# A change to a kernel

A Trainium2 kernel in raw Bass. Each change is traced through the code before it is run; then its result is given, and at the end why.

## The inputs

From the reference program:

~~~python
D_MODEL = 1024
BATCH = 1
SEQ = 512
DEPTH = 1
PLE_DIM = 256
HEAD_DIM = 64
MOBA_HEADS = 8
MOBA_BLOCK = 256
MOBA_TOPK = 3
MOBA_Q_CHUNK = 32
NSA_HEADS = 8
NSA_KV_GROUPS = 2
NSA_HPG = NSA_HEADS // NSA_KV_GROUPS
NSA_CMP_LEN = 32
NSA_CMP_STRIDE = 16
NSA_CMP_HIDDEN = 2 * HEAD_DIM
NSA_SEL_BLOCK = 64
NSA_SEL_TOPN = 16
NSA_WINDOW = 512
NSA_Q_CHUNK = 64
WIN_Q_BLOCK = 128
REL_BUCKETS = 32
REL_MAX_DIST = 128
N_ATTN_HEADS = MOBA_HEADS + NSA_HEADS
MOBA_WIDTH = MOBA_HEADS * HEAD_DIM
NSA_WIDTH = NSA_HEADS * HEAD_DIM
NSA_KV_WIDTH = NSA_KV_GROUPS * HEAD_DIM
NSA_GATE_COLS = 3 * NSA_HEADS
MERGE_COLS = 2 * D_MODEL
IN_SIZES = (MOBA_WIDTH, MOBA_WIDTH, MOBA_WIDTH, NSA_WIDTH) + (NSA_KV_WIDTH,) * 6 + (NSA_GATE_COLS, MERGE_COLS)
IN_COLS = 3 * MOBA_WIDTH + NSA_WIDTH + 6 * NSA_KV_WIDTH + NSA_GATE_COLS + MERGE_COLS
D_FF = 128 * (-(-8 * D_MODEL // (3 * 128)))
CONV_W = 3
RMS_EPS = 1e-6
SCALE = HEAD_DIM ** -0.5
kernel_name = 'hybrid_moba_nsa_convffn_ple'
~~~

The reference program's inputs, by name, type and shape:

~~~text
x: float32 [1, 512, 1024]
p: float32 [1, 1, 512, 256]
rel_bias: float32 [16, 32]
attn_norm: float32 [1, 1024]
w_in: float32 [1, 1024, 4888]
moba_q_gain: float32 [1, 64]
moba_k_gain: float32 [1, 64]
nsa_q_gain: float32 [1, 64]
nsa_k_gain: float32 [1, 3, 64]
cmp_pos_k: float32 [1, 32, 64]
cmp_w1_k: float32 [1, 2048, 128]
cmp_w2_k: float32 [1, 128, 64]
cmp_pos_v: float32 [1, 32, 64]
cmp_w1_v: float32 [1, 2048, 128]
cmp_w2_v: float32 [1, 128, 64]
w_br_moba: float32 [1, 512, 1024]
w_br_nsa: float32 [1, 512, 1024]
w_o: float32 [1, 1024, 1024]
ffn_norm: float32 [1, 1024]
w_up: float32 [1, 1024, 5632]
conv_w: float32 [1, 3, 5632]
conv_b: float32 [1, 5632]
w_down: float32 [1, 2816, 1024]
w_ple_gate: float32 [1, 1024, 1024]
w_ple: float32 [1, 256, 1024]
~~~

## The kernel

This version passes the check below. Parts that the changes do not touch are left out, as marked.

~~~python
import itertools
from contextlib import ExitStack
import numpy as np
import concourse.bass as bass
from concourse import mybir
ALU = mybir.AluOpType
ACT = mybir.ActivationFunctionType
F32 = mybir.dt.float32
F32R = mybir.dt.float32r
I32 = mybir.dt.int32
AX = mybir.AxisListType.X
P = 128
S, D, DH = 512, 1024, 64
# ... lines 14 to 52 left out
def layer(nc, A, out):
# ... lines 54 to 121 left out
        w, row, stop = PROJ[t]
# ... lines 123 to 153 left out
    TAIL = [(k, slice(0, S)) for k in range(7)] + [(7, slice(0, 256)), (7, slice(256, 512))]
# ... lines 155 to 165 left out
    w1_d = [A["cmp_w1_k"].rearrange("l (c p) h -> p (l c) h", p=P), A["cmp_w1_v"].rearrange("l (c p) h -> p (l c) h", p=P)]
# ... lines 167 to 170 left out
    with ExitStack() as ctx:
        def sem(n):
            return ctx.enter_context(nc.semaphore(n))
        R = ctx.enter_context(nc.sbuf_tensor("split_arena", [P, 16384], F32R))
        F = ctx.enter_context(nc.sbuf_tensor("plain_arena", [P, 14272], F32))
# ... lines 176 to 179 left out
        PS = ctx.enter_context(nc.psum_tensor("banks", [P, 8, 512], F32))
        def r3(o, a, b, arena=R):
            return arena[:, o:o + a * b].rearrange("p (a b) -> p a b", a=a)
        def f3(o, a, b):
            return F[:, o:o + a * b].rearrange("p (a b) -> p a b", a=a)
# ... lines 185 to 189 left out
        V = AF[:, 8192:10240].rearrange("p (s t c) -> p s t c", s=4, t=NT)
        VC = AF[:, 10240:10496].rearrange("p (g c) -> p g c", g=2)
        QQ = [r3(o, 2, S, AR) for o in (0, 1024, 2048)]
        Kh = AR[:, 3072:5120].rearrange("p (s e q) -> p s e q", s=2, e=2)
        Kl = AR[:, 5120:7168].rearrange("p (s e q) -> p s e q", s=2, e=2)
        KC = r3(7168, 2, 64, AR)
        KCh, KCl = KC[:, :, 0:32], KC[:, :, 32:64]
        yTh, yTl = r3(0, KT, S), r3(4096, KT, S)
        h2h, h2l = r3(0, KT, S), r3(4096, KT, S)
        W2h, W2l = r3(8192, RING, 512), r3(12288, RING, 512)
        mTh, mTl = r3(0, KT, S, L), r3(4096, KT, S, L)
        pTh, pTl = r3(20480, 2, S, L), r3(21504, 2, S, L)
        gTh, gTl = r3(0, NF, S, L), r3(NF * S, NF, S, L)
        raw = f3(0, KT, CW)
        graw = f3(3072, KT, P)
        strip = F[:, 4096:6144].rearrange("p (s e c) -> p s e c", s=2, e=2)
        prob = f3(6144, 4, S)
        xnat = f3(4096, NT, D)
        tcmp = f3(6144, 4, S)
        qkv = f3(8192, NT, CW)
        sq = F[:, 9728:10752].rearrange("p (t c) -> p t c", t=NT)
        qn = F[:, 9728:11776].rearrange("p (t v c) -> p t v c", t=NT, v=4)
# ... lines 212 to 218 stand in the diff
        rows = f3(9216, 3, P)
        ytmp = f3(8192, 7, S)
        raw2 = f3(0, RING, 512)
        x1T = f3(4096, KT, S)
        xs = F[:, 8192:9216]
        gb = f3(9216, 2, S)
        ga = f3(10240, 4, S)
        spare = F[:, 12288:12800]
        sumsq = F[:, 12288:12800]
        xg = F[:, 9216:10240]
        sqt = f3(8192, 4, S)
        rdiag = F[:, 9216:9728]
        rbc = F[:, 9728:10240]
        hst = f3(10240, 2, S)
        ppst = [F[:, o:o + S] for o in (11264, 11776, 8192, 8704)]
        ya, yl = f3(8192, 2, S), f3(10240, 2, S)
        x2n = f3(8192, NT, D)
        thb = f3(4096, 4, S)
        ppb = f3(6144, 4, S)
        ident = F[:, 12800:12928]
        cst = F[:, 12928:13168]
        gsig = F[:, 13168:13264].rearrange("p (t c) -> p t c", t=NT)
# ... lines 241 to 244 left out
        hid = F[:, 13728:13852]
        sqt2 = f3(13728, 2, 256)
        kcn = F[:, 13852:13852 + 256].rearrange("p (g c) -> p g c", g=2)
        w2c = F[:, 14108:14236].rearrange("p (v c) -> p v c", v=2)
        neg8 = st[:, 100:102]
        mneg, rsum = st[:, 0:4], st[:, 4:8]
        rsum_c, mneg_c = st[:, 104:112], st[:, 112:120]
        ssx = st[:, 16:20]
        ss = st[:, 20:36]
        s_k = st[:, 36:38]
        CONVB, POSK, POSV, GQ, CONVW = 16, 60, 76, 92, 98
        x_in = [sem(f"x_in{i}") for i in range(NT)]
        const_in, rbt_in, w2c_in = sem("const_in"), sem("rbt_in"), sem("w2c_in")
        raw0_in = [sem("raw0_in0"), sem("raw0_in1")]
        raw_in = [sem(f"raw_in{k}") for k in range(KT)]
        graw_in = sem("graw_in")
        strip_in = [sem("strip_in0"), sem("strip_in1")]
        skew_out = sem("skew_out")
        w1k_in = sem("w1k_in")
        y_out, g_out = sem("y_out"), sem("g_out")
        y_in = sem("y_in")
        pool_const = sem("pool_const")
        rtab_done = sem("rtab_done")
        x_sq = sem("x_sq")
        h_nat = sem("h_nat")
# ... lines 270 to 275 stand in the diff
        w_hi, w_lo = sem("w_hi"), [sem("w_lo_even"), sem("w_lo_odd")]
        g_hi, g_lo = sem("g_hi"), [sem("g_lo_first"), sem("g_lo_second")]
        w_used, gate_filled = sem("w_used"), sem("gate_filled")
        dup_pool, dup_act = sem("dup_pool"), sem("dup_act")
        qkv_done = sem("qkv_done")
        sq_done, ss_done = sem("sq_done"), sem("ss_done")
        guess_done, root_done = sem("guess_done"), sem("root_done")
        norm_done = sem("norm_done")
        vec_hi, vec_lo = sem("vec_hi"), sem("vec_lo")
        v_done = sem("v_done")
        gate_tanh = sem("gate_tanh")
        gsig_tanh = sem("gsig_tanh")
        tcmp_a, tcmp_b = sem("tcmp_a"), sem("tcmp_b")
        bp_done = sem("bp_done")
        strip_c_clear, strip_c_done, ones_again = sem("strip_c_clear"), sem("strip_c_done"), sem("ones_again")
        vc_done = sem("vc_done")
        hid_done = sem("hid_done")
        kcn_done = sem("kcn_done")
        kc_hi, kc_lo = sem("kc_hi"), sem("kc_lo")
        score, biased, exped = sem("score"), sem("biased"), sem("exped")
        rinv, scaled, scaled_cmp = sem("rinv"), sem("scaled"), sem("scaled_cmp")
        turned, pt_done = sem("turned"), sem("pt_done")
        pv_done = sem("pv_done")
# ... lines 299 to 357 left out
            if n < 4:
                return n % 2, e
            return (n - 4) // 2, (0 if br == "slc" else 1)
        def vslot(n):
            return n if n < 4 else (n - 4) // 2
        def qslot(n):
            return 2 if n == NPAIR - 1 else n % 2
        def vec_groups(w):
            n = w - 1
            if w == 6:
                return [(0, 2, "q", qslot(5), GQ + 2), (2, 4, "q", qslot(7), GQ + 2)]
            if n < 4:
                return [(0, 2, "q", qslot(n), GQ), (2, 4, "k", n % 2, GQ + 1)]
            return [(0, 2, "q", qslot(n), GQ + 2), (2, 3, "k", (n - 4) // 2, GQ + 4), (3, 4, "k", (n - 4) // 2, GQ + 5)]
        def x_again(tt):
            if tt < 2:
                return x1T[:, :, (2 + tt) * P:(3 + tt) * P]
            return (xs if tt == 2 else xg).rearrange("p (k c) -> p k c", k=KT)
        p_nat = x1T[:, :, 3 * P:4 * P]
        def tail_bank(k, cs):
            return k if cs.start == 0 else 0
        def x_bank(tt):
            return (4, 6, 4, 4)[tt]
        def up_bank(u):
            return 4 * ((u + 1) % 2)
        cmp_bank = {"hidden": 2, "out": 7, "turned": 5}
        def cmp_steps(t):
            return sum(s["br"] == "cmp" for s in STEPS[:t + 1])
        def cat(br):
            return {"cmp": 0, "slc": 1, "win": 2}[br]
        block = ctx.enter_context(nc.Block())
        @block.sync
        def _(sp):
            for tt in range(NT):
                sp.dma_start(xnat[:, tt, :], x_d[tt]).then_inc(x_in[tt], 16)
            def load_unit(w, kts):
                for kt in kts:
                    if w > 0:
                        wait_weights(sp, w - 1, kt)
                    if w <= 4:
                        n = w - 1
                        src = win[kt][:, 0:1536].rearrange("p (a c) -> p a c", a=3)[:, :, n * P:(n + 1) * P]
                        sp.dma_start(raw[:, kt, :].rearrange("p (a c) -> p a c", a=3), src).then_inc(raw_in[kt], 16)
                    else:
                        n = w - 5
                        if w == 6:
                            src = win[kt][:, C_NQ:C_NQ + 512].rearrange("p (a b c) -> p a b c", a=2, b=2)[:, :, 1, :]
                            sp.dma_start(raw[:, kt, 0:2 * P].rearrange("p (a c) -> p a c", a=2), src).then_inc(raw_in[kt], 16)
                        else:
                            sp.dma_start(raw[:, kt, 0:P], win[kt][:, C_NQ + n * P:C_NQ + (n + 1) * P]).then_inc(raw_in[kt], 16)
                            g = n // 2
# ... lines 409 to 419 left out
            def load_gate_weights(j):
                if j > 0:
                    sp.wait_ge(g_lo[0], j)
                    sp.wait_ge(g_lo[1], j)
                sp.dma_start(graw[:, :, :], A["w_in"].rearrange("l (k p) n -> p (l k) n", p=P)[
                    :, :, C_MG + j * P:C_MG + (j + 1) * P]).then_inc(graw_in, 16)
# ... lines 426 to 436 left out
                      (rows[POSV:POSV + 16, 0, :], A["cmp_pos_v"].rearrange("l (r a) c -> (l r) (a c)", a=2)),
                      (rows[:, 1, :], cw[0:P, :]), (rows[0:4, 2, :], cw[P:P + 4, :])]
            for dst, src in blocks:
                sp.dma_start(dst, src).then_inc(const_in, 16)
            def load_chunk(c):
                kind, a, kt = CHUNKS[c]
                if c >= RING:
                    sp.wait_ge(w2_lo, c - RING + 1)
                dst = raw2[:, c % RING, :]
                n0, n1 = a * 512, (a + 1) * 512
                src = {"bra": lambda: brm[kt][:, n0:n1], "brb": lambda: brn[kt][:, n0:n1], "wo": lambda: wo_d[kt][:, n0:n1],
                       "ple": lambda: pl_d[kt][:, n0:n1], "dn": lambda: dn_d[kt][:, n0:n1], "pg": lambda: pg_d[kt][:, n0:n1],
                       "up": lambda: up_d[kt][:, :, a * 256:(a + 1) * 256]}[kind]()
                if kind == "up":
                    dst = dst.rearrange("p (h c) -> p h c", h=2)
                sp.dma_start(dst, src).then_inc(raw2_in[c % RING], 16)
            wk = A["w_in"].rearrange("l (k p) n -> p (l k) n", p=P)
            for half in range(2):
                ks = slice(4 * half, 4 * half + 4)
                sp.dma_start(raw[:, ks, 0:256], wk[:, ks, C_KC:C_KC + 256]).then_inc(raw0_in[half], 16)
                sp.dma_start(raw[:, ks, 256:280], wk[:, ks, C_NG:C_NG + 24]).then_inc(raw0_in[half], 16)
            load_gate_weights(0)
# ... lines 459 to 466 stand in the diff
                width = part.shape[1]
# ... lines 468 to 477 stand in the diff
            load_unit(3, range(KT))
            load_gate_weights(3)
            for t in range(T):
                n, k = STEPS[t]["n"], STEPS[t]["k"]
                if k == 0 and n + 1 < NPAIR:
                    load_strips(n + 1)
                if n == NPAIR - 1 and k == 1:
                    wait_weights(sp, W_UNITS - 1, KT - 2)
                    wait_weights(sp, W_UNITS - 1, KT - 1)
                    for c in range(6):
                        load_chunk(c)
                if k == 4 and n > 0:
                    spill_y(n - 1)
                if n == NPAIR - 1 and k == 5:
                    sp.wait_ge(y_out, 16 * 7)
                    for m in range(7):
                        sp.dma_start(ytmp[:, m, :], y_d[m]).then_inc(y_in, 16)
                if t in SPLIT and SPLIT[t][0] + 1 < W_UNITS:
                    load_unit(SPLIT[t][0] + 1, SPLIT[t][1])
                for j, end in gate_end.items():
                    if t == end + 1:
                        spill_gate(j)
                if t in GSPLIT and GSPLIT[t] + 1 < NGATE:
                    load_gate_weights(GSPLIT[t] + 1)
# ... lines 502 to 517 left out
            sp.wait_ge(turned, T)
# ... lines 519 to 555 left out
            for i, (k, cs) in enumerate(TAIL):
                sp.wait_ge(o_done, i + 1)
                ng, tt = k // 4, k % 4
                part = slice(ng * 512 + cs.start, ng * 512 + cs.stop)
# ... lines 560 to 564 left out
        def _(pool):
            pool.memset(ident, 0.0).then_inc(pool_const, 1)
# ... lines 567 to 569 left out
            pool.affine_select(out=ident, in_=ident, compare_op=ALU.not_equal, fill=1.0, base=0,
# ... lines 571 to 606 left out
            def root(w, half, rounds):
                number = 2 * (w - 2) + half
                c = slice(8 * half, 8 * half + 8)
# ... lines 610 to 621 left out
                        pool.wait_ge(root_done, done + 4)
            pool.wait_ge(h_nat, 2 * NT)
            for kt in range(KT):
                pool.wait_ge(w_hi, kt + 1)
                pool.tensor_tensor(Wl[:, kt, 0:ucols(0)], raw[:, kt, 0:ucols(0)], Wh[:, kt, 0:ucols(0)].bitcast(F32), ALU.subtract).then_inc(w0_lo, 1)
            split_gate(0)
            pool.wait_ge(rbt_in, 16)
            pool.wait_ge(pool_const, 8)
            for b, (lo, hi) in enumerate(bucket_edges()):
                ins = pool.tensor_scalar(rtab[:, S - hi:S - lo], rbt[:, b:b + 1].broadcast_to([16, hi - lo]), -1.0, None, ALU.mult)
            ins.then_inc(rtab_done, 1)
            pool.wait_ge(cst_done, 1)
            for tt in range(2):
                pool.wait_ge(qkv_done, tt + 1)
                for a in range(2):
                    ins = pool.tensor_copy(qn[:, tt, :, a * DH:(a + 1) * DH], qkv[:, tt, 0:256].rearrange("p (v c) -> p v c", v=4))
            ins.then_inc(dup_pool, 1)
            split_unit(1, range(KT))
            split_gate(1)
            for kv in range(2):
                for g in range(2):
                    pool.wait_ge(tcmp_b, 2 * kv + g + 1)
# ... lines 644 to 650 stand in the diff
                        ins = pool.tensor_tensor(o[:, g, 8 * half:8 * half + 8, :], tk,
                                                 pos.unsqueeze(2).broadcast_to([P, 8, NCMP]), ALU.add)
                ins.then_inc(bp_done, 1)
            split_unit(2, range(KT))
            take_values(1)
            split_gate(2)
            def y_low(m):
                pool.wait_ge(yt_hi, m + 1)
                pool.tensor_tensor(yTl[:, m, :], ytmp[:, m, :], yTh[:, m, :].bitcast(F32), ALU.subtract).then_inc(yt_lo[0], 1)
            for t in range(T + 1):
                if t >= T - 1:
                    y_low(2 * (t - T + 1))
                if t >= 1:
                    scale(t - 1)
                if t == T:
                    break
                if t in SPLIT:
                    split_unit(*SPLIT[t])
                if t in VALUES and VALUES[t] != 6:
                    take_values(VALUES[t])
                if t in ROOT:
                    root(*ROOT[t])
# ... lines 673 to 698 left out
        def _(act):
# ... lines 700 to 707 left out
            def take_proj(w, tt):
                act.wait_ge(proj_filled, 4 * w + tt + 1)
                if w == 1:
                    act.wait_ge(dup_pool, 1)
                    act.wait_ge(dup_act, 1)
                    act.wait_ge(gsig_tanh, 1)
                if w > 1:
                    act.wait_ge(norm_done, 2 if w == 2 else norm_number(w - 1, tt))
                    if w < 7 and tt == 0:
                        act.wait_ge(v_done, w - 1)
                nc.scalar.activation(qkv[:, tt, 0:ucols(w)], PS[:, proj_bank(w, tt), 0:ucols(w)], ACT.Copy).then_inc(qkv_done, 1)
            def w_high(w, kts):
                for kt in kts:
                    wait_unit(act, w, kt)
                    nc.scalar.activation(Wh[:, kt, 0:ucols(w)], raw[:, kt, 0:ucols(w)], ACT.Copy).then_inc(w_hi, 1)
# ... lines 723 to 730 left out
            def squares(w):
                k = nvec(w)
                act.wait_ge(qkv_done, 4 * w + 4)
                act.wait_ge(cmp_hidden, 1)
                nc.scalar.activation(sq[:, :, 0:k * DH], qkv[:, :, 0:k * DH], ACT.Square).then_inc(sq_done, 1)
            def vec_high(x):
# ... lines 737 to 739 left out
                nc.scalar.activation(dst, PS[:, vec_bank(1, x), :], ACT.Copy, scale=cst[:, g:g + 1]).then_inc(vec_hi, 1)
            def tile_high(w, tt):
                n, q = w - 1, slice(P * tt, P * (tt + 1))
# ... lines 743 to 745 left out
                for v0, v1, kind, sl, g in vec_groups(w):
                    dst = QQ[sl][:, :, q] if kind == "q" else Kh[:, sl, v0 - 2:v1 - 2, q]
                    ins = nc.scalar.activation(dst, PS[:, 1, P * v0:P * v1].rearrange("p (v c) -> p v c", v=v1 - v0), ACT.Copy, scale=cst[:, g:g + 1])
# ... lines 749 to 759 left out
            def gather_strip(n):
# ... lines 761 to 765 left out
                for q in range(NT):
                    c0 = P * (NT - 1 - q) + CMP_LEN - 1
                    m = 7 + 8 * q
                    ins = nc.scalar.activation(strip_c[:, q, :, 0:m], strip[:, n % 2, :, c0:c0 + 16 * (m - 1) + 1:16], ACT.Copy)
                ins.then_inc(strip_c_done, 1)
            def take_probs(t):
                s = STEPS[t]
                u, i = s["u"], s["i"]
                act.wait_ge(turned, t + 1)
                if u >= 4:
                    act.wait_ge(pv_done, values_of[u - 4])
                if s["br"] == "cmp":
                    nc.scalar.activation(PT[:, u % 4, 0, :], PS[:, 4 + t % 2, :], ACT.Copy).then_inc(pt_done, 1)
                else:
                    nc.scalar.activation(PT[:, u % 4, 0:i + 1, P * i:P * (i + 1)],
                                         PS[:, 4 + t % 2, 0:P * (i + 1)].rearrange("p (j q) -> p j q", j=i + 1), ACT.Copy).then_inc(pt_done, 1)
            def take_gate(j):
                act.wait_ge(gate_filled, j + 1)
                if j > 0:
                    act.wait_ge(g_out, 16 * j)
                nc.scalar.activation(gstage, PS[:, 7, :], ACT.Tanh, scale=0.5).then_inc(gate_tanh, 1)
            def gate_high(j):
                act.wait_ge(graw_in, 16 * (j + 1))
                act.wait_ge(gate_filled, j - 1)
                nc.scalar.activation(Gh[j % 2], graw, ACT.Copy).then_inc(g_hi, 1)
            def split_chunk(c):
# ... lines 792 to 796 left out
                    act.wait_ge(vec_filled, vec_number(W_UNITS - 1, 3))
                nc.scalar.activation(W2h[:, c % RING, :], raw2[:, c % RING, :], ACT.Copy).then_inc(w2_hi, 1)
            w_high(0, range(KT))
            act.wait_ge(cst_turned, 3)
            nc.scalar.activation(cst[:, 0:CONVW + P + 4], PS[:, 0, 0:CONVW + P + 4], ACT.Copy).then_inc(cst_done, 1)
            act.wait_ge(cst_done, 1)
            for kt in range(KT):
                act.wait_ge(x_turned, kt + 1)
                nc.scalar.activation(hTh[:, kt, :], PS[:, turn_bank(kt), :], ACT.Copy, scale=cst[:, kt:kt + 1]).then_inc(hT_hi, 1)
            for tt in range(NT):
                if tt >= 2:
                    act.wait_ge(proj_filled, tt + 1)
                    for a in range(2):
                        ins = nc.scalar.activation(qn[:, tt, :, a * DH:(a + 1) * DH],
                                                   PS[:, proj_bank(0, tt), 0:256].rearrange("p (v c) -> p v c", v=4), ACT.Copy)
                    if tt == 3:
                        ins.then_inc(dup_act, 1)
                take_proj(0, tt)
            act.wait_ge(qkv_done, 4)
            nc.scalar.activation(gsig, qkv[:, :, 256:280], ACT.Tanh, scale=0.5).then_inc(gsig_tanh, 1)
            for x in range(4):
                act.wait_ge(vec_filled, x + 1)
                nc.scalar.activation(tcmp[0:DH, x, :], PS[0:DH, vec_bank(0, x), :], ACT.Copy).then_inc(tcmp_a, 1)
# ... lines 820 to 832 stand in the diff
                vec_high(2 * tt + 1)
            act.wait_ge(cmp_out, 1)
            vps = PS[0:NCMP, cmp_bank["out"], P:2 * P].rearrange("p (g c) -> p g c", g=2)
            act.wait_ge(pool_const, 8)
            act.wait_ge(kcn_done, 1)
            for e in range(2):
                ins = nc.scalar.activation(VC[32 * e:32 * e + NCMP, :, e * DH:(e + 1) * DH], vps, ACT.Copy)
            ins.then_inc(vc_done, 1)
            act.wait_ge(cmp_turned, 1)
            for g in range(2):
                ins = nc.scalar.activation(KCh[:, g, 0:NCMP], PS[:, cmp_bank["turned"], 32 * g:32 * g + NCMP], ACT.Copy, scale=cst[:, GQ + 3:GQ + 4])
            ins.then_inc(kc_hi, 1)
            take_proj(2, 2)
            for tt in range(3):
                squares_tile(2, tt)
            for t in range(T + LAG):
                n, k, w = (STEPS[t]["n"], STEPS[t]["k"], STEPS[t]["n"] + 2) if t < T else (NPAIR, 0, 0)
                for j, end in gate_end.items():
                    if t == end + 1:
                        take_gate(j)
                for done in proj_end(t):
                    take_proj(*done)
                    squares_tile(*done)
# ... lines 856 to 872 left out
                if T - 2 <= t < T + 2:
                    for m in range(2 * (t - T + 2), min(2 * (t - T + 2) + 2, 7)):
                        nc.scalar.activation(yTh[:, m, :], ytmp[:, m, :], ACT.Copy).then_inc(yt_hi, 1)
                    split_chunk(4 + t - T + 2)
            act.wait_ge(pv_done, values_count[T - 1])
            nc.scalar.activation(yTh[:, 7, :], PS[:, 6, :], ACT.Copy).then_inc(yt_hi, 1)
            def take_x(tt):
                for half in range(2):
                    b = x_bank(tt) + half
                    act.wait_ge(xs_tr, tt + 1)
                    nc.scalar.activation(x1T[:, 4 * half:4 * half + 4, P * tt:P * (tt + 1)],
                                         PS[:, b, :].rearrange("p (k q) -> p k q", k=4), ACT.Copy).then_inc(xT_done, 1)
# ... lines 885 to 899 left out
            def gelu(f):
                act.wait_ge(ya_conv, f + 1)
                nc.scalar.activation(ya[:, f % 2, :], ya[:, f % 2, :], ACT.Gelu_apprx_tanh).then_inc(gelu_done, 1)
            def g_high(f):
# ... lines 904 to 906 left out
                nc.scalar.activation(gTh[:, f, :], ya[:, f % 2, :], ACT.Copy).then_inc(gT_hi, 1)
            def take_pp(k):
# ... lines 909 to 913 left out
                nc.scalar.activation(ppst[k % 4], PS[:, k % 4, :], ACT.Copy, scale=0.5).then_inc(pp_ev, 1)
            for c in range(RING, NC + 10):
# ... lines 916 to 920 left out
                if kind == "brb" and kt == 3:
                    for m in range(4):
                        i = 4 * a + m
                        act.wait_ge(br_sum, i + 1)
                        nc.scalar.activation(mTh[:, i, :], ga[:, m, :], ACT.Copy, scale=0.5).then_inc(mT_hi, 1)
                if kind == "wo" and a == 0 and kt in (3, 6):
                    take_x({3: 2, 6: 3}[kt])
                if kind == "wo" and a == 0 and kt == 4:
                    for k in range(2):
                        act.wait_ge(p_tr, k + 1)
                        nc.scalar.activation(pTh[:, k, :], PS[:, 6 + k, :], ACT.Copy).then_inc(pT_hi, 1)
# ... lines 932 to 941 left out
                if kind == "ple" and (a, kt) == (1, 0):
                    act.wait_ge(bc_mm, 1)
                    nc.scalar.activation(rbc, PS[:, 4, :], ACT.Copy).then_inc(bc_done, 1)
                    for i in range(KT):
                        act.wait_ge(h2_f, i + 1)
                        nc.scalar.activation(h2h[:, i, :], hst[:, i % 2, :], ACT.Copy).then_inc(h2_hi, 1)
# ... lines 948 to 961 left out
                if kind == "dn" and kt == NF - 1:
                    for m in range(4):
                        i = 4 * a + m
                        act.wait_ge(x2_done, i + 1)
                        nc.scalar.activation(h2h[:, i, :], x1T[:, i, :], ACT.Copy).then_inc(x2_hi, 1)
# ... lines 967 to 981 left out
        def _(dve):
# ... lines 983 to 1036 left out
            dve.wait_ge(pool_const, 4)
            for kt in range(KT):
                dve.wait_ge(hT_hi, kt + 1)
                nc.vector.scalar_tensor_tensor(out=hTl[:, kt, :], in0=PS[:, turn_bank(kt), :], scalar=cst[:, kt:kt + 1],
                                               in1=hTh[:, kt, :].bitcast(F32), op0=ALU.mult, op1=ALU.subtract).then_inc(hT_lo, 1)
            for c in (GQ, GQ + 2):
                link(nc.vector.tensor_scalar(cst[:, c:c + 1], cst[:, c:c + 1], -(DH ** -0.5), None, ALU.mult))
            gate_high(0)
            gate_low(0)
            split_unit(1, range(KT))
            for x in range(4):
                dve.wait_ge(tcmp_a, x + 1)
                nc.vector.tensor_copy(tcmp[DH:P, x, 0:S - 1], PS[DH:P, vec_bank(0, x), 1:S]).then_inc(tcmp_b, 1)
            dve.wait_ge(gsig_tanh, 1)
            link(nc.vector.tensor_scalar(gsig, gsig, 0.5, 0.5, ALU.mult, ALU.add))
            nc.vector.memset(gsig[0:CMP_LEN - 1, 0, 0:HN], 0.0)
            gate_high(1)
            gate_low(1)
            def sums(w, tt):
                k, q = nvec(w), (w - 2) * NT + tt
                dve.wait_ge(sq_done, q + 2)
                nc.vector.reduce_sum(ss[:, k * tt:k * (tt + 1)], sqt2[:, q % 2, 0:k * DH].rearrange("p (v c) -> p v c", v=k), AX).then_inc(ss_done, 1)
            def norm_first():
# ... lines 1060 to 1066 stand in the diff
                    v = slice(half, 4, 2)
                    for a in range(2):
                        ins = nc.vector.tensor_tensor(qn[:, :, v, a * DH:(a + 1) * DH], i[:, :, v, :],
                                                      r[:, :, v].unsqueeze(3).broadcast_to([P, NT, 2, DH]), ALU.mult)
                    ins.then_inc(norm_done, 1)
            def guess(w, half):
                c = slice(8 * half, 8 * half + 8)
                dve.wait_ge(ss_done, NT * (w - 2) + 2 * half + 2)
                if w > 2:
                    dve.wait_ge(norm_done, norm_number(w - 1, 2 * half + 1))
                first_guess(rq[:, c], st[:, 40:56][:, c], st[:, 60:76][:, c], ss[:, c], 1.0 / DH, guess_done)
            def normalise(w, tt):
                dve.wait_ge(root_done, 12 * (2 * (w - 2) + tt // 2 + 1))
                y = rq[:, 4 * tt:4 * tt + 4]
                dve.wait_ge(vec_filled, vec_number(w - 1, 3 if w == 2 else tt))
                o = qn[:, tt].rearrange("p v (a c) -> p v a c", a=2)
                i = qkv[:, tt, 0:2 * P].rearrange("p (v c) -> p v c", v=4).unsqueeze(2).broadcast_to([P, 4, 2, DH])
                r = y.unsqueeze(2).unsqueeze(3).broadcast_to([P, 4, 2, DH])
                nc.vector.tensor_tensor(o, i, r, ALU.mult).then_inc(norm_done, 1)
            def vec_low(x):
                dve.wait_ge(vec_hi, x + 1)
                c = column(1, x)
                if c < 2:
# ... lines 1090 to 1094 left out
            def tile_low(w, tt):
                q = slice(P * tt, P * (tt + 1))
# ... lines 1097 to 1104 left out
            def bias(t):
# ... lines 1106 to 1108 left out
                if t >= 4:
                    dve.wait_ge(turned, t - 3)
# ... lines 1111 to 1145 left out
            kps = PS[0:NCMP, cmp_bank["out"], 0:P]
            vps = PS[0:NCMP, cmp_bank["out"], P:2 * P].rearrange("p (g c) -> p g c", g=2)
# ... lines 1148 to 1164 left out
            for g in range(2):
                ins = nc.vector.scalar_tensor_tensor(out=KCl[:, g, 0:NCMP], in0=PS[:, cmp_bank["turned"], 32 * g:32 * g + NCMP], scalar=cst[:, GQ + 3:GQ + 4],
# ... lines 1167 to 1172 left out
            for t in range(T + LAG):
# ... lines 1174 to 1176 left out
                if 1 <= t <= T:
                    invert(t - 1)
                if t < T and STEPS[t]["br"] == "cmp":
                    bias(t)
                for done in proj_end(t):
                    sums(*done)
                if t - 1 in TURN:
                    tile_low(*TURN[t - 1])
                if t in SPLIT:
                    w_low(*SPLIT[t])
                if t in TILE:
                    normalise(*TILE[t])
                if t in GUESS:
                    guess(*GUESS[t])
                if t in GSPLIT:
                    gate_low(GSPLIT[t])
                if T - 1 <= t < T + 2:
                    m = 2 * (t - T + 1) + 1
                    dve.wait_ge(yt_hi, m + 1)
                    nc.vector.tensor_tensor(yTl[:, m, :], ytmp[:, m, :], yTh[:, m, :].bitcast(F32), ALU.subtract).then_inc(yt_lo[1], 1)
                if t < T and n > 0 and k == VLAG - 1:
                    dve.wait_ge(pv_done, values_count[last_t[n - 1]])
# ... lines 1199 to 1205 stand in the diff
            for mg in range(2):
                for m in range(4):
                    dve.wait_ge(chunk_done, cidx[("bra", mg, 3)] + 1)
                    dve.wait_ge(ga_in[m], 16 * (mg + 1))
                    nc.vector.scalar_tensor_tensor(out=ga[:, m, :], in0=ga[:, m, :], scalar=1.0, in1=PS[:, m, :],
                                                   op0=ALU.add, op1=ALU.mult).then_inc(brA_done, 1)
                for m in range(4):
                    i = 4 * mg + m
                    dve.wait_ge(chunk_done, cidx[("brb", mg, 3)] + 1)
                    dve.wait_ge(gb_in[i % 2], 16 * (i // 2 + 1))
                    dve.wait_ge(brA_done, i + 1)
                    nc.vector.scalar_tensor_tensor(out=gb[:, i % 2, :], in0=gb[:, i % 2, :], scalar=1.0, in1=PS[:, 4 + m, :],
                                                   op0=ALU.add, op1=ALU.mult).then_inc(brB_done, 1)
                    dve.wait_ge(brB_done, i + 1)
                    nc.vector.tensor_tensor(ga[:, m, :], ga[:, m, :], gb[:, i % 2, :], ALU.add).then_inc(br_sum, 1)
                for m in range(4):
                    i = 4 * mg + m
                    dve.wait_ge(mT_hi, i + 1)
                    nc.vector.scalar_tensor_tensor(out=mTl[:, i, :], in0=ga[:, m, :], scalar=0.5, in1=mTh[:, i, :].bitcast(F32),
                                                   op0=ALU.mult, op1=ALU.subtract).then_inc(mT_lo, 1)
            for k in range(2):
                dve.wait_ge(pT_hi, k + 1)
# ... lines 1228 to 1242 left out
            for tt in range(NT):
                ins = nc.vector.tensor_scalar(rdiag[:, tt * P:(tt + 1) * P], ident, st[:, 80 + tt:81 + tt], None, ALU.mult)
# ... lines 1245 to 1298 left out
        def _(pe):
# ... lines 1300 to 1303 left out
            def turn_consts():
                pe.wait_ge(const_in, 16 * 11)
                pe.wait_ge(pool_const, 4)
                for k, (o0, nr) in enumerate(((0, CONVW), (CONVW, P), (CONVW + P, 4))):
                    nc.tensor.transpose(PS[:, 0, o0:o0 + nr], rows[0:nr, k, :], ident[0:nr, 0:nr]).then_inc(cst_turned, 1)
            def turn_input(kt):
# ... lines 1310 to 1313 left out
                for tt in range(NT):
                    pe.wait_ge(h_nat, NT * (kt // 4) + tt + 1)
                    ins = nc.tensor.transpose(PS[:, turn_bank(kt), P * tt:P * (tt + 1)], xnat[:, tt, P * kt:P * (kt + 1)], ident)
                ins.then_inc(x_turned, 1)
            def project(w, tt, kts=range(KT)):
# ... lines 1319 to 1325 left out
                for kt in kts:
                    wait_weights(pe, w, kt)
                    pe.wait_ge(hT_lo, kt + 1)
                    t_ = slice(P * tt, P * (tt + 1))
# ... lines 1330 to 1334 left out
            def turn_vector(w, x):
# ... lines 1336 to 1345 left out
                    pe.wait_ge(norm_done, column(w, x) % 2 + 1)
                for tt in range(NT):
                    ins = nc.tensor.transpose(PS[:, vec_bank(w, x), P * tt:P * (tt + 1)], qn[:, tt, column(w, x), :], ident)
                ins.then_inc(vec_filled, 1)
            def turn_tile(w, tt):
                pe.wait_ge(vec_lo, vec_number(w, tt) - 5)
                pe.wait_ge(norm_done, norm_number(w, tt))
                for v in range(4):
                    ins = nc.tensor.transpose(PS[:, 1, P * v:P * (v + 1)], qn[:, tt, v, :], ident)
                ins.then_inc(vec_filled, 1)
            def gate(j, kts=range(KT)):
                if kts[0] == 0:
                    pe.wait_ge(g_lo[0], j + 1)
                    if j:
                        pe.wait_ge(gate_tanh, j)
                    if j == 2:
                        pe.wait_ge(vc_done, 1)
                    if j in (3, 4, 5):
                        pe.wait_ge(qkv_done, 4 * j + 4)
                for kt in kts:
                    if kt == 4:
                        pe.wait_ge(g_lo[1], j + 1)
# ... lines 1368 to 1385 stand in the diff
                    for g in range(2):
                        o = (2 * kv + g) * DH
                        ins = nc.tensor.matmul(PS[0:NCMP, cmp_bank["out"], o:o + DH], hid[:, 62 * kv + 31 * g:62 * kv + 31 * (g + 1)], w2c[:, kv, :],
                                               start=True, stop=True)
                ins.then_inc(cmp_out, 1)
            def turn_compressed_keys():
                pe.wait_ge(kcn_done, 1)
                for g in range(2):
                    ins = nc.tensor.transpose(PS[:, cmp_bank["turned"], 32 * g:32 * g + NCMP], kcn[0:NCMP, g, :], ident[0:NCMP, 0:NCMP])
                ins.then_inc(cmp_turned, 1)
# ... lines 1396 to 1403 stand in the diff
                    pe.wait_ge(vec_lo, vectors_needed(n, s["k"]))
                o = PS[:, 2 + t % 2, :]
                if s["br"] == "cmp":
                    pe.wait_ge(kc_lo, 1)
                    g = (n - 4) // 2
                    for q in range(NT):
                        for e in range(2):
                            oq = o[:, P * q + 64 * e:P * q + 64 * e + 64]
                            ins = nc.tensor.matmul(oq, QQ[qslot(n)][:, e, P * q:P * (q + 1)], KC[:, g, :], start=True, stop=True)
                else:
                    ks, ke = kslot(n, e, s["br"])
                    nk = P * (i + 1)
                    nc.tensor.matmul(o[:, 0:nk], QQ[qslot(n)][:, e, P * i:P * (i + 1)], Kh[:, ks, ke, 0:nk], start=True, stop=False)
                    ins = nc.tensor.matmul(o[:, 0:nk], QQ[qslot(n)][:, e, P * i:P * (i + 1)], Kl[:, ks, ke, 0:nk], start=False, stop=True)
                ins.then_inc(score, 1)
            def turn_probs(t):
                s = STEPS[t]
                if s["br"] == "cmp":
                    pe.wait_ge(scaled_cmp, cmp_steps(t))
                else:
                    pe.wait_ge(scaled, t + 1 - cmp_steps(t))
                if t == 0:
# ... lines 1426 to 1430 left out
                if s["br"] == "cmp":
                    for q in range(NT):
                        ins = nc.tensor.transpose(PS[:, 4 + t % 2, P * q:P * (q + 1)], prob[:, t % 4, P * q:P * (q + 1)], ident)
                else:
                    for j in range(s["i"] + 1):
                        ins = nc.tensor.transpose(PS[:, 4 + t % 2, P * j:P * (j + 1)], prob[:, t % 4, P * j:P * (j + 1)], ident)
                ins.then_inc(turned, 1)
# ... lines 1438 to 1462 left out
            def project_first():
                pe.wait_ge(cst_done, 1)
                for pair in ((0, 1), (2, 3)):
                    for kt in range(KT):
                        wait_weights(pe, 0, kt)
                        pe.wait_ge(hT_lo, kt + 1)
                        for tt in pair:
                            t_ = slice(P * tt, P * (tt + 1))
                            ins = three(PS[:, proj_bank(0, tt), 0:ucols(0)], hTh[:, kt, t_], hTl[:, kt, t_], Wh[:, kt, 0:ucols(0)], Wl[:, kt, 0:ucols(0)],
                                        kt == 0, kt == KT - 1)
                            if kt == KT - 1:
                                ins.then_inc(proj_filled, 1)
                        if pair[1] == NT - 1 and kt < KT - 1:
                            ins.then_inc(w_used, 1)
            warm(20)
            turn_consts()
            warm(16)
            for kt in range(KT):
                turn_input(kt)
            project_first()
            gate(0)
            for x in range(4):
# ... lines 1485 to 1494 stand in the diff
            turn_vector(1, 1)
            project(2, 1)
            turn_vector(1, 2)
            turn_vector(1, 3)
            turn_compressed_keys()
            project(2, 2)
            for t in range(T):
                if STEPS[t]["k"]:
                    scores(t)
                if t >= LAG:
                    turn_probs(t - LAG)
                if t >= VLAG and STEPS[t - VLAG]["due"]:
                    values(t - VLAG)
                opens = t in PROJ and PROJ[t][1] % KT == 0
                if t in GATE and opens:
                    gate(*GATE[t])
                if t in PROJ:
                    for part in segments(t):
                        project(*part)
                if not STEPS[t]["k"]:
                    scores(t)
                if t in GATE and not opens:
# ... lines 1517 to 1519 left out
            def turn_x(tt):
# ... lines 1521 to 1525 left out
                for kt in range(KT):
                    ins = nc.tensor.transpose(PS[:, b + kt // 4, P * (kt % 4):P * (kt % 4 + 1)], x_again(tt)[:, kt, :], ident)
                ins.then_inc(xs_tr, 1)
            def turn_p():
                pe.wait_ge(p_in, 16 * NT)
                pe.wait_ge(brB_done, 8)
                for k in range(2):
                    for tt in range(NT):
                        ins = nc.tensor.transpose(PS[:, 6 + k, P * tt:P * (tt + 1)], p_nat[:, 2 * tt + k, :], ident)
# ... lines 1535 to 1548 left out
            def turn_x2(half):
                pe.wait_ge(x2_done, 4 * half + 4)
                for tt in range(NT):
                    for kt in range(4):
                        ins = nc.tensor.transpose(PS[:, 4 * half + tt, P * kt:P * (kt + 1)], x1T[:, 4 * half + kt, P * tt:P * (tt + 1)], ident)
                    ins.then_inc(x2_tr, 1)
            for c in range(NC):
# ... lines 1556 to 1643 left out
                for m in (0, 1, 3, 2) if kind == "brb" else range(4):
                    cs = slice(P * m, P * (m + 1))
# ... lines 1646 to 1658 left out
            def last_gate(kt, k, cs):
                w_, t_ = cidx[("pg", 1, kt)] % RING, slice(P * (k - 4), P * (k - 3))
# ... lines 1661 to 1688 left out
~~~

## The check

Each version is built for the chip and then run in the instruction-level simulator with its race detector on. The run must end, and the outputs must be finite and agree with the reference within bounds. A version can fail by a data race, a semaphore race, a deadlock, NaN or inf, wrong values, a read of memory that it has not written, or a refusal by the build. The simulator fills memory that was never written with NaN and refuses most reads of bytes that still belong to an earlier tile.

## Change 1, to the kernel above

~~~diff
--- before.py
+++ after.py
@@ -212,7 +212,8 @@
         bp = f3(9728, 2, 1024)
         ystage = F[:, 11776:12288]
         gstage = F[:, 12288:12800]
-        w1k = f3(4096, 16, P)
+        w1 = [f3(4096, 16, P), AF[:, 0:2048].rearrange("p (a b) -> p a b", a=16)]
+        hid_rows = AF[:, 2048:2176]
         rtab = F[0:16, 11776:12288]
         masked = F[0:16, 13536:13664]
         rbt = F[0:16, 8900:8932]
@@ -270,6 +271,7 @@
         proj_filled, vec_filled = sem("proj_filled"), sem("vec_filled")
         cst_turned, x_turned = sem("cst_turned"), sem("x_turned")
         cmp_hidden, cmp_out, cmp_turned = sem("cmp_hidden"), sem("cmp_out"), sem("cmp_turned")
+        hid_act, hid_turned = sem("hid_act"), sem("hid_turned")
         hT_hi, hT_lo = sem("hT_hi"), sem("hT_lo")
         cst_done = sem("cst_done")
         w0_lo = sem("w0_lo")
@@ -459,8 +461,9 @@
             for v, nm in enumerate(("cmp_w2_k", "cmp_w2_v")):
                 sp.dma_start(w2c[:, v, :], A[nm].rearrange("l k n -> (l k) n")).then_inc(w2c_in, 16)
             sp.wait_ge(x_turned, KT)
-            sp.dma_start(w1k, w1_d[0]).then_inc(w1k_in, 16)
+            sp.dma_start(w1[0], w1_d[0]).then_inc(w1k_in, 16)
             load_unit(1, range(KT))
+            sp.dma_start(w1[1], w1_d[1]).then_inc(w1k_in, 16)
             load_gate_weights(1)
             sp.wait_ge(rtab_done, 1)
             for c0, part in ((0, rtab), (S, masked)):
@@ -468,10 +471,8 @@
                 sp.dma_start(skew_d[:, :, c0:c0 + width], part.unsqueeze(1).broadcast_to([16, NREP, width])).then_inc(skew_out, 16)
             spill_gate(0)
             load_unit(2, range(KT))
+            load_gate_weights(2)
             sp.wait_ge(cmp_hidden, 1)
-            sp.dma_start(w1k, w1_d[1]).then_inc(w1k_in, 16)
-            load_gate_weights(2)
-            sp.wait_ge(cmp_hidden, 2)
             sp.wait_ge(skew_out, 32)
             load_strips(0)
             spill_gate(1)
@@ -644,7 +645,7 @@
                 pool.wait_ge(tcmp_a, 2 * kv + 2)
                 pool.wait_ge(vec_filled, 4)
                 for half in range(2):
-                    o = bp[:, kv, 0:992].rearrange("p (g l n) -> p g l n", g=2, l=16)
+                    o = bp[:, kv, 0:992].rearrange("p (l g n) -> p g l n", g=2, l=16)
                     pos = cst[:, (POSV if kv else POSK) + 8 * half:(POSV if kv else POSK) + 8 * half + 8]
                     for g in range(2):
                         tk = tcmp[:, 2 * kv + g, 16 * half:16 * half + 496].rearrange("p (n l) -> p l n", l=16)[:, 0:16:2, :]
@@ -820,13 +821,15 @@
             take_gate(0)
             for tt in range(3):
                 take_proj(1, tt)
+            act.wait_ge(cmp_hidden, 1)
             for kv in range(2):
-                act.wait_ge(cmp_hidden, kv + 1)
-                nc.scalar.activation(hid[:, kv * 62:kv * 62 + 62], PS[:, cmp_bank["hidden"] + kv, 0:62], ACT.Gelu_apprx_tanh).then_inc(hid_done, 1)
-                if kv == 0:
-                    take_proj(1, 3)
-                    squares(1)
-                    take_gate(1)
+                r = slice(64 * kv, 64 * kv + 62)
+                nc.scalar.activation(hid_rows[r, :], PS[r, cmp_bank["hidden"], 0:P], ACT.Gelu_apprx_tanh).then_inc(hid_act, 1)
+            take_proj(1, 3)
+            squares(1)
+            act.wait_ge(hid_turned, 1)
+            nc.scalar.activation(hid, PS[:, cmp_bank["hidden"] + 1, 0:124], ACT.Copy).then_inc(hid_done, 1)
+            take_gate(1)
             for tt in range(2):
                 take_proj(2, tt)
                 vec_high(2 * tt)
@@ -1060,7 +1063,7 @@
                 dve.wait_ge(sq_done, 1)
                 link(nc.vector.reduce_sum(ss.rearrange("p (t v) -> p t v", t=NT), sq.rearrange("p t (v c) -> p t v c", v=4), AX))
                 rsqrt(rq[:, 0:16], ss, 1.0 / DH, 16)
-                dve.wait_ge(cmp_hidden, 2)
+                dve.wait_ge(cmp_hidden, 1)
                 r = rq[:, 0:16].rearrange("p (t v) -> p t v", t=NT)
                 i = qkv[:, :, 0:2 * P].rearrange("p t (v c) -> p t v c", v=4)
                 for half in range(2):
@@ -1199,7 +1202,7 @@
                     if n > 1:
                         dve.wait_ge(y_out, 16 * (n - 1))
                     else:
-                        dve.wait_ge(cmp_hidden, 2)
+                        dve.wait_ge(cmp_hidden, 1)
                     nc.vector.tensor_copy(ystage, PS[:, 6, :]).then_inc(y_evac, 1)
             dve.wait_ge(yt_hi, 8)
             nc.vector.tensor_tensor(yTl[:, 7, :], PS[:, 6, :], yTh[:, 7, :].bitcast(F32), ALU.subtract).then_inc(y_evac, 1)
@@ -1368,18 +1371,24 @@
                     ins = three(PS[:, 7, :], Gh[j % 2][:, kt, :], Gl[j % 2][:, kt, :], hTh[:, kt, :], hTl[:, kt, :], kt == 0, kt == KT - 1)
                 if kts[-1] == KT - 1:
                     ins.then_inc(gate_filled, 1)
-            def compress(kv):
-                pe.wait_ge(w1k_in, 16 * (kv + 1))
-                pe.wait_ge(bp_done, kv + 1)
+            def compress():
+                pe.wait_ge(w1k_in, 32)
+                pe.wait_ge(bp_done, 2)
                 pe.wait_ge(hT_lo, KT)
-                o = bp[:, kv, 0:992].rearrange("p (g l n) -> p g l n", g=2, l=16)
                 for c in range(16):
-                    wt = w1k[:, c, :]
-                    ins = nc.tensor.matmul(PS[:, cmp_bank["hidden"] + kv, 0:62].rearrange("p (g n) -> p g n", g=2), wt, o[:, :, c, :],
-                                           start=(c == 0), stop=(c == 15))
+                    for kv in range(2):
+                        o = bp[:, kv, 0:992].rearrange("p (l m) -> p l m", l=16)
+                        ins = nc.tensor.matmul(PS[64 * kv:64 * kv + 62, cmp_bank["hidden"], 0:P], o[:, c, :], w1[kv][:, c, :],
+                                               start=(c == 0), stop=(c == 15))
                 ins.then_inc(cmp_hidden, 1)
+            def turn_hidden():
+                pe.wait_ge(hid_act, 2)
+                for kv in range(2):
+                    r = slice(64 * kv, 64 * kv + 62)
+                    ins = nc.tensor.transpose(PS[:, cmp_bank["hidden"] + 1, 62 * kv:62 * kv + 62], hid_rows[r, :], ident[r, r])
+                ins.then_inc(hid_turned, 1)
             def compress_out():
-                pe.wait_ge(hid_done, 2)
+                pe.wait_ge(hid_done, 1)
                 pe.wait_ge(w2c_in, 32)
                 pe.wait_ge(gate_tanh, 2)
                 for kv in range(2):
@@ -1396,8 +1405,10 @@
             def scores(t):
                 s = STEPS[t]
                 n, e, i = s["n"], s["e"], s["i"]
-                if t < 2:
-                    pe.wait_ge(hid_done, t + 1)
+                if t == 0:
+                    pe.wait_ge(hid_act, 2)
+                if t == 1:
+                    pe.wait_ge(hid_done, 1)
                 if t >= 2:
                     pe.wait_ge(biased, t - 1)
                 if vectors_needed(n, s["k"]):
@@ -1485,10 +1496,10 @@
                 turn_vector(0, x)
             for tt in range(NT):
                 if tt == 3:
-                    compress(0)
+                    compress()
                 project(1, tt)
+            turn_hidden()
             gate(1)
-            compress(1)
             project(2, 0)
             compress_out()
             turn_vector(1, 0)
~~~

### Trace

1. The hunks in order:
- `w1k` becomes `w1`: F[4096:6144] plus AF[0:2048]. `hid_rows` is AF[2048:2176].
- New semaphores `hid_act` and `hid_turned`.
- SP: `w1[0]` is loaded as before. `w1[1]` is loaded after `load_unit(1)`, and the waits around the old second load collapse to `cmp_hidden` 1.
- Pool: `bp` order goes from (g l n) to (l g n).
- ACT: two Gelus from bank 2 into `hid_rows`, then a Copy from bank 3 into `hid`; `take_gate(1)` comes later.
- DVE: two waits on `cmp_hidden` go from 2 to 1.
- PE: one `compress()` with swapped operands, a new `turn_hidden()`, a new wait count in `compress_out`, and changed waits in `scores` for t = 0 and 1.

2. Do the new AF ranges collide with anything printed? The definitions of AF and AR are left out. If both start at the same base, AF[0:2048] is QQ[0] and QQ[1], and AF[2048:2176] lies in QQ[2]. QQ[0] is first filled by `vec_high(0)` on ACT. That follows ACT's `act.wait_ge(cmp_hidden, 1)`, which the last matmul of `compress` raises. QQ[2] belongs to n == NPAIR-1, long after `hid_turned`. On printed lines these reuses are ordered. Whether hidden views share the range earlier cannot be seen.

3. Is `w1` complete at its reads? The semaphore gets 16 from each load, and PE waits for 32, the full count of both. No partial count is relied on. `w1[0]` lands over `xnat` only after `x_turned` KT, as before. The strips reuse F[4096:6144] after `cmp_hidden` 1, which now covers all 32 matmuls.

4. The layout of `bp`: Pool's view "p (l g n) -> p g l n" writes element (g, l, n) at l*62 + g*31 + n. PE views the same 992 elements as (l m), m = g*31 + n. For c = 0 it reads 0..61, for c = 7 it reads 434..495, for c = 15 it reads 930..991. These match. Both halves of both kv are finished at `bp_done` 2.

5. The `compress` matmul: stationary `o[:, c, :]` is [128, 62], moving `w1[kv][:, c, :]` is [128, 128], so the output is [62, 128]. It goes to partitions 0..61 or 64..125 of bank 2. Start partitions 0 and 64 are legal column positions, and 128 fp32 columns fit a bank. Does the second `start=True` clear the first group's bits? The Trainium skill's PSUM page gives the zero region as bank times written quadrants: kv 0 owns quadrants 0 and 1, kv 1 owns 2 and 3. The interleaved sums survive. These are different column tiles with full K = 128, which may share a bank.

6. Could the new order lock up? `compress()` sits before `project(1, 3)` and needs `bp_done` 2. Pool needs `tcmp_b` 4 and `tcmp_a` 4, which come from `turn_vector(0, x)` already issued. SP reaches the `w1[1]` load after `load_unit(1)`, which needs only unit 0 consumed. ACT raises `hid_act` 2 straight after `cmp_hidden`, then takes (1, 3), which PE issues before `turn_hidden()`. PE waits `hid_act` 2, ACT waits `hid_turned` 1, then `take_gate(1)` waits for `gate(1)`, issued next. `compress_out` waits `hid_done` 1 and `gate_tanh` 2, both reached before ACT's `take_proj(2, 0)`. The chain has no cycle in what is printed.

7. Reuse of `bp`: `sq` at F[9728:10752] and `qn` at F[9728:11776] overlap both kv parts. `squares` and `norm_first` wait `cmp_hidden` 1, now meaning both are read. The DVE wait before `ystage` is equally strong.

8. Banks 2 and 3 against `scores`: t = 0 writes bank 2 after `hid_act` 2, when both Gelus have read it. t = 1 writes bank 3 after `hid_done` 1, when the Copy has read it. Bank 3 is now written before `gate(1)` rather than after. The old `compress(1)` had no wait on `qkv_done` beyond its own, and `proj_bank` is left out, so an earlier bank 3 reader cannot be ruled in or out.

9. `turn_hidden` in detail. For kv = 0 the input is `hid_rows[0:62, :]` with `ident[0:62, 0:62]`. For kv = 1 it is `hid_rows[64:126, :]` with `ident[64:126, 64:126]`, a true identity block on the same partitions. Outputs are [128, 62] at columns 0..61 and 62..123 of bank 3, and the Copy takes 124 columns. Values are right: hid column 62*kv + 31*g + n matches `compress_out`.

10. Which part of the array does each transpose use? K is 62, so the first occupies array rows from 0 in a 64-row tile and the second starts at row 64: two different row tiles of one mode. Both write all four quadrants of bank 3. Nothing stands between them; `ins.then_inc(hid_turned, 1)` is only on the second. Does PE queue order close this? The skill's PSUM page says different row tiles may not access one PSUM bank at the same time and software must synchronise them; it reports a collision error at 4 or more fp32 columns. Here there are 62. The TensorE page has tiles in distinct row groups running concurrently, with starts about 4 ns apart. Finishing in order does not prevent overlapping writes, and disjoint columns do not help, since the bank and quadrant are the unit. This stays open: two unordered accesses to one bank.

11. The old `compress` used K = 128 throughout and the old path had no such transpose pair. `turn_compressed_keys` also writes one bank twice, but both inputs start at partition 0, so one row tile. `compress_out` is K = 128. The hazard is new with `turn_hidden`.

12. Weighing: numerics, semaphore counts and reuse hold on the printed lines. The one unclosed place is the pair of transposes from row tiles 0 and 64 into bank 3, met on every schedule because they are adjacent on PE. The forecast is a PSUM bank conflict between them. The remaining doubt is whether the check models row-tile concurrency; if it does not, the version should pass unless hidden views collide with AF[0:2176].

Verdict before the run: it fails with a data race (chance of passing: 42 in 100).

### Result

The version failed with a data race.

~~~text
PsumBankConflict: PSUM bank conflict (core 0): PE WRITE(banks) and the earlier PE WRITE(banks) both use PSUM bank 3, partitions 0-31, and nothing orders them: the earlier instruction is PE instruction #336 and engine PE is only synchronized with PE instructions through #311. PSUM collision: two Tensor Engine matmuls from different row tiles (stationary operands at SBUF partitions 0 and 64, tiling mode 64x128) write the same PSUM bank quadrant (partitions 0-127 and 0-127) without ordering. The PE array runs different row tiles of one tiling mode concurrently; on trn2 this is NRT error 1004 (PSUM_COLLISION) at 4 or more fp32 columns per matmul and silently wrong sums at 1-2 columns.
Prior Instruction I-6059 :  PE Matmult wait:S[hid_act]>=2 out=[dt.float32@banks_set+1536:[[4096, 128], [1, 62]]] in=[dt.float32@plain_arena_set+12800:[[14272, 62], [1, 62]], dt.float32@attention_plain_set+2048:[[10496, 62], [1, 128]]] start_tensor_calc=True stop_tensor_calc=True is_transpose=True tile_size=(64, 128) tile_position=(0, 0) 
Current Instruction I-6060 :  PE Matmult out=[dt.float32@banks_set+1598:[[4096, 128], [1, 62]]] in=[dt.float32@plain_arena_set+926272:[[14272, 62], [1, 62]], dt.float32@attention_plain_set+673792:[[10496, 62], [1, 128]]] start_tensor_calc=True stop_tensor_calc=True is_transpose=True tile_size=(64, 128) tile_position=(64, 0)  update:S[hid_turned]++1
~~~

## Trying a fix

Step 10 found it: I-6059 at `tile_position=(0, 0)` and I-6060 at `(64, 0)` both write bank 3 (offsets 1536 and 1598). The second needs a wait on the first's completion, and the `hid` Copy must then await both; separate banks would need further reuse waits.

~~~diff
--- before.py
+++ after.py
@@ -828,5 +828,5 @@
             take_proj(1, 3)
             squares(1)
-            act.wait_ge(hid_turned, 1)
+            act.wait_ge(hid_turned, 2)
             nc.scalar.activation(hid, PS[:, cmp_bank["hidden"] + 1, 0:124], ACT.Copy).then_inc(hid_done, 1)
             take_gate(1)
@@ -1386,6 +1386,7 @@
                 for kv in range(2):
                     r = slice(64 * kv, 64 * kv + 62)
-                    ins = nc.tensor.transpose(PS[:, cmp_bank["hidden"] + 1, 62 * kv:62 * kv + 62], hid_rows[r, :], ident[r, r])
-                ins.then_inc(hid_turned, 1)
+                    if kv == 1:
+                        pe.wait_ge(hid_turned, 1)
+                    nc.tensor.transpose(PS[:, cmp_bank["hidden"] + 1, 62 * kv:62 * kv + 62], hid_rows[r, :], ident[r, r]).then_inc(hid_turned, 1)
             def compress_out():
                 pe.wait_ge(hid_done, 1)
~~~

Each transpose now raises `hid_turned` on completion. PE waits for 1 before the second, whose increment is ordered after that wait; ACT waits for the total of 2 before the Copy. The first transpose needs only `hid_act` 2, so the wait adds no cycle. The remaining risk is a second fault hidden by the first, such as reuse of AF[0:2176] or of bank 3 through a left-out view. Printed orderings make that unlikely. Chance of passing: 86 in 100.

The patched version passed the check.

The run confirms the cause in the simulator; the patched version was not run on a chip. The patch cures the fault: the second transpose starts after the first completes, giving up only their overlap. "separate banks would need further reuse waits" is a guess at left-out lines. Bank 2 is free after `hid_act` 2, and `compress_out` waits on `hid_done` before `scores`; only left-out `proj_bank` could forbid it.

## Why change 1 failed

The Trainium skill's PSUM page gives the rule: different row tiles may not access one PSUM bank at the same time, and software must order them. Before the change the hidden values came from matmuls over all 128 partitions, each using every row of the array, so no two row tiles existed there. A chip would be exposed too, by that page's account of error 1004, though this kernel was not run there.

The trace in hindsight. The forecast was right, and step 10 decided it.

Step 7's "overlap both kv parts" is wrong for `sq`: F[9728:10752] is exactly the kv 0 half of `bp`, and only `qn`, F[9728:11776], covers both. Step 8's "no wait on `qkv_done` beyond its own" reads as if there were one of its own: the old `compress` waited on `w1k_in`, `bp_done` and `hT_lo`, and had none on `qkv_done`.

Steps 2 and 8 rested on left-out lines (AF and AR bases, `proj_bank`). The patched version keeps those AF ranges and bank 3 and passes, so those doubts close for the simulator only. The first result also settles step 12's doubt whether the check models row-tile concurrency.

To carry over. When one full-K operation is replaced by transposes or matmuls whose operands start at different partitions such as 0 and 64, work out each row tile and check that any two PE writes from different row tiles of one tiling mode either go to different PSUM banks or quadrants or are ordered by a completion wait or an explicit drain; disjoint columns and in-order completion are not enough.
